# A change to a kernel

A Trainium2 kernel in raw Bass. Each change is traced through the code before it is run; then its result is given, and at the end why.

## The inputs

From the reference program:

~~~python
D_MODEL = 1024
BATCH = 1
SEQ = 512
DEPTH = 1
D_MIX = D_MODEL
D_HG = D_MIX // 2
HG_HEAD_DIM = 128
HG_HEADS = D_HG // HG_HEAD_DIM
D_RG = D_MIX - D_HG
RG_BLOCKS = 8
RG_BLOCK_DIM = D_RG // RG_BLOCKS
RG_CONV_W = 4
RG_CONV_LEFT = RG_CONV_W // 2
RG_C = 8.0
D_FF = 2816
CHUNK = 64
EPS = 1e-6
N_MOD = 9
IN_COLS = 5 * D_HG + 2 * D_RG
kernel_name = "hymba_hgrn2_rglru_macaron_adaln"
~~~

The reference program's inputs, by name, type and shape:

~~~text
x: float32 [1, 512, 1024]
c: float32 [1, 1024]
w_ada: float32 [1, 1024, 9216]
b_ada: float32 [1, 9216]
ffn1_norm: float32 [1, 1024]
ffn1_w1: float32 [1, 1024, 2816]
ffn1_w3: float32 [1, 1024, 2816]
ffn1_w2: float32 [1, 2816, 1024]
mix_norm: float32 [1, 1024]
w_in: float32 [1, 1024, 3584]
hg_lb_fwd: float32 [2, 512]
hg_lb_bwd: float32 [2, 512]
hg_out_norm: float32 [1, 128]
rg_conv_w: float32 [1, 4, 512]
rg_conv_b: float32 [1, 512]
rg_wa_fwd: float32 [1, 8, 64, 64]
rg_ba_fwd: float32 [1, 512]
rg_wx_fwd: float32 [1, 8, 64, 64]
rg_bx_fwd: float32 [1, 512]
rg_lam_fwd: float32 [1, 512]
rg_wa_bwd: float32 [1, 8, 64, 64]
rg_ba_bwd: float32 [1, 512]
rg_wx_bwd: float32 [1, 8, 64, 64]
rg_bx_bwd: float32 [1, 512]
rg_lam_bwd: float32 [1, 512]
w_out: float32 [1, 1024, 1024]
ffn2_norm: float32 [1, 1024]
ffn2_w1: float32 [1, 1024, 2816]
ffn2_w3: float32 [1, 1024, 2816]
ffn2_w2: float32 [1, 2816, 1024]
final_norm: float32 [1024]
~~~

## The kernel

This version passes the check below. Parts that the changes do not touch are left out, as marked.

~~~python
from contextlib import ExitStack
import numpy as np
import concourse.bass as bass
from concourse import mybir
F32 = mybir.dt.float32
F32R = mybir.dt.float32r
U8 = mybir.dt.uint8
ALU = mybir.AluOpType
ACT = mybir.ActivationFunctionType
P = 128
T = 512
D = 1024
FF = 2816
KD = D // P
KF = FF // P
TC = T // P
HEADS = 4
RT = 4
N_MOD = 9
EPS = 1e-6
UNIT = KD * P
HALF_UNITS = KF // 2
PAIR_UNITS = HALF_UNITS - 4
LEVELS = (64, 32, 16, 8, 4, 2, 1)
U_FFN1 = 0
U_MIX = U_FFN1 + 3 * KF
N_Z = 28
U_OUT = U_MIX + N_Z
U_FFN2 = U_OUT + 8
N_UNITS = U_FFN2 + 3 * KF
Z_UNITS = ([("v", 0), ("v", 1)] + [("rx", i) for i in range(4)] + [("v", 2), ("v", 3)]
# ... lines 32 to 34 left out
EVACS = [sum(w != "v" for w, _ in Z_UNITS[:m + 1]) for m in range(len(Z_UNITS))]
TANH_MIN = -1.0 + 2.0 ** -24
OUT_BLOCKS = ([(k, o) for k in range(6) for o in range(4)] + [(k, o) for k in range(5) for o in (4, 5)]
              + [(k, o) for k in (6, 7) for o in range(4)] + [(k, o) for k in (5, 6, 7) for o in (4, 5)]
              + [(k, o) for o in (6, 7) for k in range(KD)])
Z_COLUMN = {"q": 0, "f": 512, "b": 1024, "v": 1536, "g": 2048, "rx": 2560, "gate": 3072}
MODS = ("sc1", "sh1", "g1", "sh2", "sc2", "g2", "sh3", "sc3", "g3")
MOD_AT = {"sh1": 0, "sc1": 1, "g1": 2, "sh2": 3, "sc2": 4, "g2": 5, "sh3": 6, "sc3": 7, "g3": 8}
VEC = {}
_at = 0
for _name, _n in (("c", 8), ("b_ada", 72), ("norm0", 8), ("norm1", 8), ("norm2", 8), ("norm3", 8),
                  ("lb", 16), ("hg_norm", 1), ("conv_w", 16), ("conv_b", 4), ("ba", 8), ("bx", 8), ("lam", 8)):
    VEC[_name] = _at
    _at += _n
N_VEC = _at
def build(nc, xt, wu, wada, vecs_in, bd_in, consts_in, out):
    with ExitStack() as ctx:
        place = [nc.sbuf_base + (-nc.sbuf_base) % 64]
        def at(name, shape, dt, offset):
            n = int(np.prod(shape[1:])) * (1 if dt == U8 else 4)
            return nc.alloc_sbuf_tensor_at(name, shape, dt, offset=offset), offset + (n + 63) // 64 * 64
        def sb(name, shape, dt=F32):
            t, place[0] = at(name, shape, dt, place[0])
            return t
        def sem(name):
            return ctx.enter_context(nc.semaphore(name))
# ... lines 61 to 66 left out
        wlo = sb("wlo", [P, 2, UNIT], F32R)
        vecs = sb("vecs", [P, N_VEC])
        ident = sb("ident", [P, P])
        ones = sb("ones", [P, P])
        epst = sb("epst", [P, 1])
        cs = sb("cs", [P, KD])
        mods = sb("mods", [P, N_MOD * KD])
        scale = sb("scale", [P, 3 * KD])
        gates = sb("gates", [P, 3 * KD])
# ... lines 76 to 83 left out
        arena = place[0]
        off = arena
        ghi, off = at("ghi", [P, KF, T], F32R, off)
        glo, off = at("glo", [P, KF, T], F32R, off)
        sq, off = at("sq", [P, 4, T], F32, off)
        silu_sb, off = at("silu_sb", [P, T], F32, off)
        g32, off = at("g32", [P, T], F32, off)
        ada, off = at("ada", [P, 4, D], F32, off)
        acc, off = at("acc", [P, D], F32, off)
        fin, off = at("fin", [P, D], F32, off)
        outt, _ = at("outt", [P, KD, T], F32, arena)
        yhi, _ = at("yhi", [P, KD, T], F32R, h_at)
        ylo, _ = at("ylo", [P, KD, T], F32R, h_at + KD * T * 4)
        off = arena
        vn, off = at("vn", [P, TC, T], F32, off)
        pt, off = at("pt", [P, TC * TC, P], F32, off)
        w3, off = at("w3", [P, 2, 3, T], F32, off)
        cum, off = at("cum", [P, 2, 2, T], F32, off)
        dif, off = at("dif", [P, 2, 2, T], F32, off)
        dec, off = at("dec", [P, 2, 2, T], F32, off)
        qk, off = at("qk", [P, 2, 2, T], F32, off)
        lg, off = at("lg", [P, 2 * 517], F32, off)
        far, off = at("far", [P, 4, P], F32, off)
        tot, off = at("tot", [P, 2, TC], F32, off)
        etot, off = at("etot", [P, 2, 2, TC], F32, off)
        lgend, off = at("lgend", [P, TC], F32, off)
        masks, off = at("masks", [P, 7, P], U8, off)
        resets, off = at("resets", [P, T], F32, off)
        osb, osq = tmp[:, 0, :], tmp[:, 1, :]
        sg, off = at("sg", [P, HEADS, T], F32, off)
        xc, off = at("xc", [P, RT, T], F32, off)
        rxp, off = at("rxp", [P, RT, T + 4], F32, off)
        hr, _ = at("hr", [P, RT, T], F32, off - RT * (T + 4) * 4)
        gg, _ = at("gg", [P, RT, T], F32, off)
        ra, off = at("ra", [P, RT, T], F32, off)
        on, _ = at("on", [P, HEADS, T], F32, off)
        rt, off = at("rt", [P, RT, T], F32, off)
        ri, off = at("ri", [P, RT, T], F32, off)
        mask_f = dif[:].rearrange("p a l t -> p (a l t)")[:, 0:7 * P]
        a2 = tmp
        bd, off = at("bd", [P, 4, RT, P], F32, off)
        psum = ctx.enter_context(nc.psum_tensor("psum", [P, 8, T], F32))
        bank = [psum[:, b, :] for b in range(8)]
        modp = psum[:, 5, 0:8]
        def sums(n):
            return bank[(6, 6, 0, 6, 7)[n]][:, 0:TC]
        def rb(n):
            return bank[(7, 7, 1, 7, 7)[n]]
        vecs_loaded, x_loaded, mix_loaded = sem("vecs_loaded"), sem("x_loaded"), sem("mix_loaded")
        ada_first = [sem(f"ada_first{i}") for i in range(4)]
        ada_loaded = [sem(f"ada_loaded{i}") for i in range(4)]
        raw_loaded = [sem(f"raw_loaded{i}") for i in range(2)]
        hi_done, lo_done, unit_used = sem("hi_done"), sem("lo_done"), sem("unit_used")
        ones_set, cs_done, small_done = sem("ones_set"), sem("cs_done"), sem("small_done")
        ada_added, mod_summed, mod_ready = sem("ada_added"), sem("mod_summed"), sem("mod_ready")
        cols_ready = sem("cols_ready")
        sq_done, sq_added, sq_used = sem("sq_done"), sem("sq_added"), sem("sq_used")
        rms_done, rinv_done = sem("rms_done"), sem("rinv_done")
        rb_done, htmp_done = sem("rb_done"), sem("htmp_done")
        hhi_done, hlo_done = sem("hhi_done"), sem("hlo_done")
        zq_done, gelu_done = sem("zq_done"), sem("gelu_done")
        silu_done, gate_prod, ghi_done, glo_done = sem("silu_done"), sem("gate_prod"), sem("ghi_done"), sem("glo_done")
        x_ready, out_ready, stored = sem("x_ready"), sem("out_ready"), sem("stored")
        masks_set = sem("masks_set")
        v_copied, z_evac, rxp_zero = sem("v_copied"), sem("z_evac"), sem("rxp_zero")
        conv_step, xc_ready = sem("conv_step"), sem("xc_ready")
        gates_summed, gate_evac, tanh_done, a_done = sem("gates_summed"), sem("gate_evac"), sem("tanh_done"), sem("a_done")
        a2_done, one_a2, root_done = sem("a2_done"), sem("one_a2"), sem("root_done")
        rg_step, rg_scanned = sem("rg_step"), sem("rg_scanned")
        clamped, k_done, ln_done = sem("clamped"), sem("k_done"), sem("ln_done")
        cum_step, cum_ready, tot_ready, etot_done = sem("cum_step"), sem("cum_ready"), sem("tot_ready"), sem("etot_done")
        dif_done, dec_done, qk_done, far_done = sem("dif_done"), sem("dec_done"), sem("qk_done"), sem("far_done")
        scored, blk_copied, blk_masked = sem("scored"), sem("blk_copied"), sem("blk_masked")
        pv_done, osb_done, osq_done, osum_done = sem("pv_done"), sem("osb_done"), sem("osq_done"), sem("osum_done")
        orms_done, orinv_done, orb_done = sem("orms_done"), sem("orinv_done"), sem("orb_done")
        on_step, on_done, yrg_done, yhi_done, y_ready = (sem("on_step"), sem("on_done"), sem("yrg_done"),
                                                         sem("yhi_done"), sem("y_ready"))
        def vec(name, i=0, n=1):
            return vecs[:, VEC[name] + i:VEC[name] + i + n]
        def mod(name, i=0, n=1):
            m = MODS.index(name) * KD + i
            return mods[:, m:m + n]
        SHIFT = ("sh1", "sh2", "sh3")
        STEPS = 4 + len(LEVELS)
        STEPS_AT = ([[0], [1, 2]] + [[g + 1] for g in range(2, 10)],
                    [[0, 1], [2], [3, 4], [5, 6], [7], [8, 9], [10]])
        QG_COUNT = {z: 1 + sum(w in "qg" for w, _ in Z_UNITS[:m]) for m, z in enumerate(Z_UNITS) if z[0] in "qg"}
        def gate_bank(dr, ct):
            return 6 - 4 * (dr and ct % 2)
        def evac_wait(eng, h, s):
            if s < 4:
                eng.wait_ge(blk_copied, 4 * h + s + 1)
            else:
                eng.wait_ge(blk_masked, (STEPS - 4) * h + s - 3)
        def step_before(h, s, n):
            g = STEPS * h + s - n
            return (g // STEPS, g % STEPS) if g >= 0 else None
        block = ctx.enter_context(nc.Block())
        @block.sync
        def _(sp_):
            sp_.dma_start(vecs[:], vecs_in).then_inc(vecs_loaded, 16)
            sp_.dma_start(ident[:], consts_in[:, 0:P]).then_inc(vecs_loaded, 16)
            for k in range(4):
                sp_.dma_start(ada[:, k, :], wada[k]).then_inc(ada_first[k], 16)
            for i in range(2):
                n = KD // 2
                sp_.dma_start(x[:, n * i:n * i + n, :], xt[T * i:T * i + T].rearrange("(d p) t -> p d t", p=P)
                              ).then_inc(x_loaded, 16)
            for k in range(4, 16):
                sp_.wait_ge(ada_added, k - 3)
                sp_.dma_start(ada[:, k % 4, :], wada[k]).then_inc(ada_first[k % 4], 16)
            for u in range(2):
                sp_.dma_start(raw[:, u, :], wu[u]).then_inc(raw_loaded[u], 16)
            with sp_.Fori(1, N_UNITS // 2) as j:
                for s in range(2):
# ... lines 199 to 206 left out
        def _(pool):
            def add_squares(n, part):
                if part == 0:
                    pool.wait_ge(sq_done, KD * n + 4)
                    nc.gpsimd.tensor_tensor(sq[:, 0:2, :], sq[:, 0:2, :], sq[:, 2:4, :], ALU.add).then_inc(sq_added, 1)
                    pool.wait_ge(sq_added, 4 * n + 1)
                    nc.gpsimd.tensor_tensor(sq[:, 0, :], sq[:, 0, :], sq[:, 1, :], ALU.add).then_inc(sq_added, 1)
                else:
                    pool.wait_ge(sq_done, KD * n + 6)
                    nc.gpsimd.tensor_tensor(sq[:, 0, :], sq[:, 0, :], sq[:, 1, :], ALU.add).then_inc(sq_added, 1)
                    pool.wait_ge(sq_done, KD * n + 7)
                    pool.wait_ge(sq_added, 4 * n + 3)
                    nc.gpsimd.tensor_tensor(sq[:, 0, :], sq[:, 0, :], sq[:, 2, :], ALU.add).then_inc(sq_added, 1)
            add_squares(0, 0)
            add_squares(0, 1)
            for k in range(8):
                pool.wait_ge(ada_added, 13 + k)
                pool.dma_start(ada[:, k % 4, :], wada[16 + k]).then_inc(ada_loaded[k % 4], 16)
                if k == 3:
                    for u in range(2):
                        pool.wait_ge(hi_done, u + 1)
                        nc.gpsimd.tensor_tensor(wlo[:, u, :], raw[:, u, :], whi[:, u, :], ALU.subtract
                                                ).then_inc(lo_done, 1)
            with pool.Fori(3, N_MOD) as j:
                for k in range(8):
                    pool.wait_ge(ada_added, 8 * j + (k - 3))
                    pool.dma_start(ada[:, k % 4, :], wada[bass.ds(8 * j + k, 1)].rearrange("a p n -> p (a n)")
                                   ).then_inc(ada_loaded[k % 4], 16)
            add_squares(1, 0)
            add_squares(1, 1)
            pool.wait_ge(unit_used, U_MIX)
            pool.wait_ge(sq_used, 3 * 2)
            pool.dma_start(bd[:], bd_in).then_inc(mix_loaded, 16)
            pool.dma_start(mask_f, consts_in[:, P + T:P + T + 7 * P]).then_inc(mix_loaded, 16)
            pool.dma_start(resets[:], consts_in[:, P:P + T]).then_inc(mix_loaded, 16)
            def square_a(dr, ct):
                gi = RT * dr + ct
                pool.wait_ge(a_done, gi + 1)
                if gi >= 2:
                    pool.wait_ge(one_a2, gi - 1)
                nc.gpsimd.tensor_tensor(a2[:, ct % 2, :], ra[:, ct, :], ra[:, ct, :], ALU.mult).then_inc(a2_done, 1)
            for ct in range(RT):
                square_a(0, ct)
            pool.wait_ge(masks_set, 1)
            for h in range(HEADS):
                p = h % 2
                pool.wait_ge(tot_ready, 2 * (h + 1))
                if h:
                    pool.wait_ge(dec_done, 9 * h)
                nc.gpsimd.tensor_tensor(dif[:, 1].rearrange("p l (c t) -> p l c t", c=TC),
                                        tot[:].unsqueeze(3).broadcast_to([P, 2, TC, P]),
                                        cum[:, p].rearrange("p l (c t) -> p l c t", c=TC),
                                        ALU.subtract).then_inc(dif_done, 1)
                for i, hw in enumerate(LEVELS):
                    e = i + 2
                    if e > 2:
                        pool.wait_ge(dec_done, 9 * h + e - 1)
                    c5 = cum[:, p].rearrange("p l (n two w) -> p l n two w", two=2, w=hw)
                    d5 = dif[:, e % 2].rearrange("p l (n two w) -> p l n two w", two=2, w=hw)
# ... lines 266 to 278 left out
        def _(act):
            def hi(j, slot):
                act.wait_ge(raw_loaded[slot], 16 * (j + 1))
                if not (isinstance(j, int) and j == 0):
                    act.wait_ge(unit_used, 2 * j + (slot - 1))
                nc.scalar.activation(whi[:, slot, :], raw[:, slot, :], ACT.Copy).then_inc(hi_done, 1)
            def hi_u(u):
                if u < N_UNITS:
                    hi(u // 2, u % 2)
            def square(n, d):
                if n == 0:
                    act.wait_ge(x_loaded, 16 * 2)
                else:
                    act.wait_ge(x_ready, KD * (n - 1) + d + 1)
                if d >= 4:
                    act.wait_ge(sq_used, 3 * n + 1)
                elif n:
                    act.wait_ge(sq_used, 3 * n)
                nc.scalar.activation(sq[:, d % 4, :], x[:, d, :], ACT.Square).then_inc(sq_done, 1)
            def root(n):
                act.wait_ge(sq_used, 3 * (n + 1))
                nc.scalar.activation(rms[:], sums(n), ACT.Sqrt, bias=epst[:], scale=1.0 / D).then_inc(rms_done, 1)
            def h_upper(n):
                if n == 0:
                    act.wait_ge(mod_ready, 2)
                for d in range(KD):
                    act.wait_ge(htmp_done, KD * n + d + 1)
                    nc.scalar.activation(hhi[:, d, :], tmp[:, d % 2, :], ACT.Identity,
                                         bias=mod(SHIFT[n], d)).then_inc(hhi_done, 1)
            def up_step(n, f, fp, i):
                j = (U_FFN1, U_FFN2)[n] // 2 + 2 * i + fp
                hi(j + 1, 0)
                act.wait_ge(unit_used, 2 * j + 1)
                if not (isinstance(f, int) and KF * n + f == 0):
                    act.wait_ge(gate_prod, f + KF * n)
                nc.scalar.activation(silu_sb[:], bank[fp], ACT.Silu).then_inc(silu_done, 1)
                hi(j + 1, 1)
                act.wait_ge(gate_prod, f + (KF * n + 1))
                nc.scalar.activation(ghi[:, bass.ds(f, 1), :].rearrange("p a t -> p (a t)"), g32[:],
                                     ACT.Copy).then_inc(ghi_done, 1)
            def ffn_up(n):
                for fp in range(2):
                    up_step(n, fp, fp, 0)
                nc.scalar.preload_act_table(ACT.Silu)
                with act.Fori(1, KF // 2) as i:
                    for fp in range(2):
                        up_step(n, 2 * i + fp, fp, i)
            def ffn_down(n):
                norm = (1, 3)[n]
                u0 = (U_FFN1, U_FFN2)[n] + 2 * KF
                nc.scalar.preload_act_table(ACT.Sqrt)
                for half in range(2):
                    u = u0 + HALF_UNITS * half
                    hi_u(u + 2)
                    if half:
                        for d in range(4):
                            square(norm, d)
                    with act.Fori(0, (PAIR_UNITS if half else HALF_UNITS - 1) // 2) as i:
                        for s in range(2):
                            v = u + 3 + s
                            hi(i + v // 2, v % 2)
                for d in range(4, KD):
                    if d < 7:
                        hi_u(u + PAIR_UNITS + d - 2)
                    square(norm, d)
                root(norm)
                hi_u(u + HALF_UNITS + 1)
            act.wait_ge(vecs_loaded, 32)
            nc.scalar.activation(cs[:], vec("c", 0, 8), ACT.Silu).then_inc(cs_done, 1)
            act.wait_ge(small_done, 1)
            nc.scalar.activation(small[:, 32:40], small[:, 32:40], ACT.Exp).then_inc(cs_done, 1)
# ... lines 350 to 362 left out
            def z_bank(m):
                act.wait_ge(unit_used, U_MIX + m + 1)
                return bank[m % 2]
# ... lines 366 to 402 left out
            def gate_post(dr, ct):
                gi = RT * dr + ct
                act.wait_ge(gates_summed, gi + 1)
                if dr:
                    act.wait_ge(rg_scanned, ct + 1)
                nc.scalar.activation(ra[:, ct, :], bank[gate_bank(dr, ct)], ACT.Tanh, bias=half_b[:, gi:gi + 1],
                                     scale=0.5).then_inc(gate_evac, 1)
                nc.scalar.activation(ri[:, ct, :], bank[gate_bank(dr, ct) + 1], ACT.Tanh, bias=half_b[:, 8 + gi:9 + gi],
                                     scale=0.5).then_inc(gate_evac, 1)
                act.wait_ge(gate_evac, 2 * gi + 1)
                nc.scalar.activation(rt[:, ct, :], ra[:, ct, :], ACT.Tanh, bias=sp4[:, gi:gi + 1],
                                     scale=sp4[:, gi:gi + 1]).then_inc(tanh_done, 1)
            def rg_exp(dr, ct):
                gi = RT * dr + ct
                act.wait_ge(tanh_done, gi + 1)
                nc.scalar.activation(ra[:, ct, :], ra[:, ct, :], ACT.Exp, bias=nsp4[:, gi:gi + 1],
                                     scale=nsp4[:, gi:gi + 1]).then_inc(a_done, 1)
            def rg_root(dr):
                for ct in range(RT):
                    act.wait_ge(one_a2, RT * dr + ct + 1)
                    nc.scalar.activation(rt[:, ct, :], rt[:, ct, :], ACT.Sqrt).then_inc(root_done, 1)
# ... lines 424 to 452 left out
            def o_copy(h):
                act.wait_ge(pv_done, h + 1)
                if h == 0:
                    act.wait_ge(one_a2, 2 * RT)
                if h:
                    act.wait_ge(on_done, h)
                    act.wait_ge(osum_done, h)
                nc.scalar.activation(osb, bank[6], ACT.Copy).then_inc(osb_done, 1)
                nc.scalar.activation(osq, bank[6], ACT.Square).then_inc(osq_done, 1)
            def o_root(h):
                act.wait_ge(osum_done, h + 1)
                nc.scalar.activation(rms[:], sums(4), ACT.Sqrt, bias=epst[:],
                                     scale=1.0 / P).then_inc(orms_done, 1)
            def gelu(k):
                act.wait_ge(z_evac, EVACS[zi[("gate", k)]])
                nc.scalar.activation(gg[:, k, :], gg[:, k, :], ACT.Gelu_apprx_tanh).then_inc(gelu_done, 1)
            def y_upper(k):
                if k < RT:
                    act.wait_ge(yrg_done, k + 1)
                else:
                    act.wait_ge(on_done, k - 3)
                act.wait_ge(unit_used, U_OUT)
                src = hr[:, k, :] if k < RT else on[:, k - RT, :]
                nc.scalar.activation(yhi[:, k, :], src, ACT.Copy).then_inc(yhi_done, 1)
# ... lines 477 to 555 left out
        def _(dve):
            def lo(j, slot):
                dve.wait_ge(hi_done, 2 * j + (slot + 1))
                nc.vector.tensor_tensor(wlo[:, slot, :], raw[:, slot, :], whi[:, slot, :],
                                        ALU.subtract).then_inc(lo_done, 1)
            def lo_u(u):
                if u < N_UNITS:
                    lo(u // 2, u % 2)
            def ada_add(j, k):
                if isinstance(j, int) and j < 2:
                    dve.wait_ge(ada_first[k % 4], 32 * j + 16 * (k // 4 + 1))
                else:
                    dve.wait_ge(ada_loaded[k % 4], 32 * j + (16 * (k // 4 + 1) - 64))
                if not (isinstance(j, int) and j == 0 and k == 0):
                    dve.wait_ge(ada_added, 8 * j + k)
                dst = acc
                if k == 7:
                    dst = fin
                    if not (isinstance(j, int) and j == 0):
                        dve.wait_ge(mod_summed, 1 * j)
                if k == 0:
                    nc.vector.tensor_scalar(dst[:], ada[:, k % 4, :], cs[:, k:k + 1], None,
                                            ALU.mult).then_inc(ada_added, 1)
                else:
                    nc.vector.scalar_tensor_tensor(dst[:], ada[:, k % 4, :], cs[:, k:k + 1], acc[:], ALU.mult,
                                                   ALU.add).then_inc(ada_added, 1)
            def mod_bias(j):
                dve.wait_ge(mod_summed, j + 1)
                nc.vector.tensor_tensor(mods[:, bass.ds(8 * j, 8)], modp, vecs[:, bass.ds(8 * j + VEC["b_ada"], 8)],
                                        ALU.add).then_inc(mod_ready, 1)
            def rms_inverse(n, done, r_done):
                dve.wait_ge(done, n + 1)
                nc.vector.reciprocal(rinv[:], rms[:]).then_inc(r_done, 1)
            def h_split(n):
                dve.wait_ge(rb_done, n + 1)
                dve.wait_ge(cols_ready, 2 * n + 1)
                for d in range(KD + 1):
                    if n == 0 and d == 1:
                        mod_bias(1)
                        dve.wait_ge(mod_ready, 2)
                    if d < KD:
                        if d >= 2:
                            dve.wait_ge(hlo_done, KD * n + d - 1)
                        nc.vector.scalar_tensor_tensor(tmp[:, d % 2, :], x[:, d, :], scale[:, KD * n + d:KD * n + d + 1],
                                                       rb(n), ALU.mult, ALU.mult).then_inc(htmp_done, 1)
                    if d:
                        dve.wait_ge(hhi_done, KD * n + d)
                        nc.vector.scalar_tensor_tensor(hlo[:, d - 1, :], tmp[:, (d - 1) % 2, :], mod(SHIFT[n], d - 1),
                                                       hhi[:, d - 1, :], ALU.add, ALU.subtract).then_inc(hlo_done, 1)
            def up_step(n, f, fp, i, mod_j=None):
                j = (U_FFN1, U_FFN2)[n] // 2 + 2 * i + fp
                ks = range(4 * fp, 4 * fp + 4) if mod_j is not None else ()
                lo(j + 1, 0)
                for k in ks[0:2]:
                    ada_add(mod_j, k)
                dve.wait_ge(unit_used, 2 * j + 2)
                dve.wait_ge(silu_done, f + (KF * n + 1))
                if not (isinstance(f, int) and KF * n + f == 0):
                    dve.wait_ge(glo_done, f + KF * n)
                nc.vector.tensor_tensor(g32[:], silu_sb[:], bank[2 + fp], ALU.mult).then_inc(gate_prod, 1)
                lo(j + 1, 1)
                dve.wait_ge(ghi_done, f + (KF * n + 1))
                nc.vector.tensor_tensor(glo[:, bass.ds(f, 1), :].rearrange("p a t -> p (a t)"), g32[:],
                                        ghi[:, bass.ds(f, 1), :].rearrange("p a t -> p (a t)"),
                                        ALU.subtract).then_inc(glo_done, 1)
                for k in ks[2:4]:
                    ada_add(mod_j, k)
            def update(n, d, src):
                if n == 1:
                    dve.wait_ge(unit_used, U_OUT + max(OUT_BLOCKS.index((KD - 1, d)) // 8 + 1, 5 + (d > 1)))
                else:
                    dve.wait_ge(unit_used, (U_FFN1, U_FFN2)[n // 2] + 2 * KF + HALF_UNITS
                                + (0 if d < 4 else PAIR_UNITS + d - 3))
                nc.vector.scalar_tensor_tensor(x[:, d, :], src, gates[:, KD * n + d:KD * n + d + 1], x[:, d, :],
                                               ALU.mult, ALU.add).then_inc(x_ready, 1)
            def columns(n):
                g, sc = ("g1", "g2", "g3")[n], ("sc2", "sc3")[n] if n < 2 else None
                dve.wait_ge(mod_ready, N_MOD)
                nc.vector.tensor_scalar(gates[:, KD * n:KD * n + KD], mod(g, 0, KD), (0.5, 1.0, 0.5)[n], None,
                                        ALU.mult).then_inc(cols_ready, 1)
                if sc:
                    nc.vector.scalar_tensor_tensor(scale[:, KD * (n + 1):KD * (n + 2)], mod(sc, 0, KD), 1.0,
                                                   vec(f"norm{n + 1}", 0, KD), ALU.add, ALU.mult).then_inc(cols_ready, 1)
            def ffn_down(n):
                branch, u0 = (0, 2)[n], (U_FFN1, U_FFN2)[n] + 2 * KF
                columns(branch)
                dve.wait_ge(cols_ready, (3, 6)[n])
                for half in range(2):
                    u = u0 + HALF_UNITS * half
                    lo_u(u + 2)
                    if n == 0 and half == 0:
                        small_values()
                    if half:
                        for d in range(4):
                            update(branch, d, bank[4 + d])
                    with dve.Fori(0, (PAIR_UNITS if half else HALF_UNITS - 1) // 2) as i:
                        for s in range(2):
                            v = u + 3 + s
                            lo(i + v // 2, v % 2)
                for d in range(4, KD):
                    if d < 7:
                        lo_u(u + PAIR_UNITS + d - 2)
                    update(branch, d, bank[d - 4])
                rms_inverse((1, 3)[n], rms_done, rinv_done)
                lo_u(u + HALF_UNITS + 1)
# ... lines 661 to 664 left out
            def step(ins):
                chain[0] += 1
                ins.then_inc(cum_step, 1)
                dve.wait_ge(cum_step, chain[0])
# ... lines 669 to 703 left out
            for k in range(8):
                ada_add(0, k)
            for k in range(8):
                ada_add(1, k)
                if k == 3:
                    mod_bias(0)
                if k == 4:
                    rms_inverse(0, rms_done, rinv_done)
            dve.wait_ge(mod_ready, 1)
            nc.vector.scalar_tensor_tensor(scale[:, 0:KD], mod("sc1", 0, KD), 1.0, vec("norm0", 0, KD), ALU.add,
                                           ALU.mult).then_inc(cols_ready, 1)
            h_split(0)
            for fp in range(2):
                up_step(0, fp, fp, 0, 2)
            with dve.Fori(1, 7) as i:
                for fp in range(2):
                    up_step(0, 2 * i + fp, fp, i, i + 2)
                mod_bias(i + 1)
            for fp in range(2):
                up_step(0, 14 + fp, fp, 7)
            mod_bias(8)
            with dve.Fori(8, KF // 2) as i:
                for fp in range(2):
                    up_step(0, 2 * i + fp, fp, i)
            ffn_down(0)
            h_split(1)
            zi = {u: m for m, u in enumerate(Z_UNITS)}
            nc.vector.memset(rxp[:, :, 0:2], 0.0).then_inc(rxp_zero, 1)
            nc.vector.memset(rxp[:, :, 2 + T:4 + T], 0.0).then_inc(rxp_zero, 1)
            conv = [0]
            def convolve(ct):
# ... lines 735 to 748 left out
            def one_minus_a2(dr, ct):
                dve.wait_ge(a2_done, RT * dr + ct + 1)
                nc.vector.scalar_tensor_tensor(rt[:, ct, :], a2[:, ct % 2, :], 1.0, rt[:, ct, :], ALU.add,
                                               ALU.mult).then_inc(one_a2, 1)
            rg = [0]
            def recur(dr, ct):
                def rstep(ins):
                    rg[0] += 1
                    ins.then_inc(rg_step, 1)
                    dve.wait_ge(rg_step, rg[0])
# ... lines 759 to 768 left out
            def z_post(m):
                what, i = Z_UNITS[m]
                lo_u(U_MIX + m + 2)
                if what in "qg":
                    dst = w3[:, i % 2, 1, :] if what == "q" else sg[:, i, :]
                    dve.wait_ge(z_evac, EVACS[m])
                    nc.vector.scalar_tensor_tensor(dst, dst, 1.0, bank[m % 2], ALU.add, ALU.mult).then_inc(zq_done, 1)
                if what in "fb":
                    t = w3[:, i % 2, 2 * "fb".index(what), :]
                    dve.wait_ge(z_evac, EVACS[m])
                    nc.vector.tensor_scalar(t, t, TANH_MIN, None, ALU.max).then_inc(clamped, 1)
# ... lines 780 to 822 left out
            def decay_far(h):
                dve.wait_ge(qk_done, 10 * h + 2)
                dve.wait_ge(etot_done, h + 1)
                for i, (e, lane, c, by) in enumerate(((0, 0, 3, 2), (1, 0, 0, 1), (1, 1, 0, 1), (0, 1, 3, 2))):
                    ins = nc.vector.tensor_scalar(far[:, i, :], qk[:, e, lane, c * P:(c + 1) * P],
                                                  etot[:, h % 2, lane, by:by + 1], None, ALU.mult)
                ins.then_inc(far_done, 1)
            def far_scores(h):
                decayed(h, 0)
                decayed(h, 1)
                decay_far(h)
            def mask_in_block(h, s):
                dve.wait_ge(scored, STEPS * h + s + 1)
                if s == 4:
                    dve.wait_ge(blk_copied, 4 * h + 4)
                else:
                    dve.wait_ge(blk_masked, 7 * h + s - 4)
                nc.vector.copy_predicated(pt[:, 0:16:5, :], masks[:, s - 4:s - 3, :].broadcast_to([P, TC, P]),
                                          bank[4 + (STEPS * h + s) % 2].rearrange("p (b t) -> p b t", b=TC)
                                          ).then_inc(blk_masked, 1)
            def o_norm(h):
                dve.wait_ge(orb_done, h + 1)
                dve.wait_ge(osb_done, h + 1)
                nc.vector.scalar_tensor_tensor(on[:, h, :], osb, half_gain, rb(4), ALU.mult,
                                               ALU.mult).then_inc(on_step, 1)
                dve.wait_ge(on_step, h + 1)
                nc.vector.tensor_tensor(on[:, h, :], on[:, h, :], sg[:, h, :], ALU.mult).then_inc(on_done, 1)
            def y_rg(k):
                dve.wait_ge(gelu_done, k + 1)
                dve.wait_ge(rg_scanned, RT + k + 1)
                nc.vector.scalar_tensor_tensor(hr[:, k, :], hr[:, k, :], 0.5, gg[:, k, :], ALU.mult,
                                               ALU.mult).then_inc(yrg_done, 1)
            def y_lower(k):
                dve.wait_ge(yhi_done, k + 1)
                src = hr[:, k, :] if k < RT else on[:, k - RT, :]
                nc.vector.tensor_tensor(ylo[:, k, :], src, yhi[:, k, :], ALU.subtract).then_inc(y_ready, 1)
# ... lines 859 to 951 left out
        def _(pe):
            def three(dst, slot, col, rhi, rlo, start, stop):
                a, b = whi[:, slot, col:col + P], wlo[:, slot, col:col + P]
                nc.tensor.matmul(dst, a, rhi, start=start, stop=False)
                nc.tensor.matmul(dst, a, rlo, start=False, stop=False)
                return nc.tensor.matmul(dst, b, rhi, start=False, stop=stop)
            def up_step(n, f, fp, i):
                j = (U_FFN1, U_FFN2)[n] // 2 + 2 * i + fp
                if isinstance(f, int) and f == 0:
                    for t in range(KD + 2):
                        for s, k in ((0, t), (1, t - 2)):
                            if not 0 <= k < KD:
                                continue
                            if k == 0:
                                pe.wait_ge(lo_done, 2 * j + 1 + s)
                            if s == 0:
                                pe.wait_ge(hlo_done, KD * (0, 2)[n] + k + 1)
                            ins = three(bank[2 * s], s, k * P, hhi[:, k, :], hlo[:, k, :], k == 0, k == KD - 1)
                            if k == KD - 1:
                                ins.then_inc(unit_used, 1)
                    return
                for s in range(2):
                    pe.wait_ge(lo_done, 2 * j + (s + 1))
                    if not (isinstance(f, int) and f < 2) or n:
                        pe.wait_ge((silu_done, gate_prod)[s], f + (KF * n - 1))
                    for k in range(KD):
                        ins = three(bank[2 * s + fp], s, k * P, hhi[:, k, :], hlo[:, k, :], k == 0, k == KD - 1)
                    ins.then_inc(unit_used, 1)
            def mod_sum(j):
                pe.wait_ge(ada_added, 8 * j + 8)
                if not (isinstance(j, int) and j == 0):
                    pe.wait_ge(mod_ready, 1 * j)
                for t in range(KD):
                    ins = nc.tensor.matmul(modp[:, t:t + 1], fin[:, t * P:(t + 1) * P], ones[:, 0:1], start=True,
                                           stop=True)
                ins.then_inc(mod_summed, 1)
            def down_unit(half, slot, rhs, first, last, wait_for):
                wait_for()
                for t in range(2):
                    rhi, rlo = rhs(t)
                    for d in range(4):
                        ins = three(bank[(4, 0)[half] + d], slot, (4 * t + d) * P, rhi, rlo, first and t == 0,
                                    last and t == 1)
                ins.then_inc(unit_used, 1)
            def rhs_of(k):
                return lambda t: tuple(g[:, bass.ds(k + t, 1), :].rearrange("p a t -> p (a t)") for g in (ghi, glo))
            def ffn_down(n):
                u0 = (U_FFN1, U_FFN2)[n] + 2 * KF
                for half in range(2):
                    u = u0 + HALF_UNITS * half
                    def wait_for(u=u, half=half):
                        pe.wait_ge(lo_done, u + 1)
                        if half == 0:
                            pe.wait_ge(glo_done, KF * n + 2)
                            pe.wait_ge(mod_ready, N_MOD)
                        else:
                            pe.wait_ge(glo_done, KF * n + KF)
                    down_unit(half, u % 2, rhs_of(0), True, False, wait_for)
                    with pe.Fori(0, (PAIR_UNITS - 1 if half else HALF_UNITS - 3) // 2) as i:
                        for s in range(2):
                            v = u + 1 + s
                            def wait_in(v=v, s=s, half=half):
                                pe.wait_ge(lo_done, 2 * i + (v + 1))
                                if half == 0:
                                    pe.wait_ge(glo_done, 4 * i + (KF * n + 4 + 2 * s))
                            down_unit(half, v % 2, rhs_of(4 * i + (2 + 2 * s)), False, False, wait_in)
                    if half == 0:
                        for s in range(2):
                            v = u + HALF_UNITS - 2 + s
                            def wait_last(v=v, s=s):
                                pe.wait_ge(lo_done, v + 1)
                                pe.wait_ge(glo_done, KF * n + KF - 2 + 2 * s)
                            down_unit(0, v % 2, rhs_of(KF - 4 + 2 * s), False, s == 1, wait_last)
                norm_sums((1, 3)[n], 0)
                for d in range(4):
                    v = u0 + HALF_UNITS + PAIR_UNITS + d
                    pe.wait_ge(lo_done, v + 1)
                    for k in range(8):
                        rhi, rlo = rhs_of(KF - 8 + k)(0)
                        ins = three(bank[d], v % 2, k * P, rhi, rlo, False, k == 7)
                    ins.then_inc(unit_used, 1)
            def norm_sums(n, part):
                if part == 0 and n:
                    pe.wait_ge(x_ready, KD * (n - 1) + 4)
                if part < 2:
                    pe.wait_ge(sq_added, 4 * n + 2 + 2 * part)
                else:
                    pe.wait_ge(sq_done, KD * n + 8)
                slot = (0, 0, 3)[part]
                for c in range(TC):
                    ins = nc.tensor.matmul(sums(n)[:, c:c + 1], sq[:, slot, c * P:(c + 1) * P], ones[:, 0:1],
                                           start=(part == 0 and c == 0), stop=(part == 2), skip_group_check=True)
                ins.then_inc(sq_used, 1)
            def keep_busy(b, n):
                for _ in range(n):
                    nc.tensor.matmul(bank[b][:, 0:P], ident[:], ones[:], start=True, stop=True)
            def norm_turn(n, b):
                norm_sums(n, 1)
                keep_busy(b, 3)
                norm_sums(n, 2)
                keep_busy(b, 5)
                norm_rb(n)
                if n < 3:
                    keep_busy(b, 11)
            def spread_roots(dst):
                for c in range(TC):
                    ins = nc.tensor.matmul(dst[:, c * P:(c + 1) * P], rinv[:, c:c + 1].broadcast_to([P, P]), ident[:],
                                           start=True, stop=True)
                return ins
            def norm_rb(n):
                pe.wait_ge(rinv_done, n + 1)
                spread_roots(rb(n)).then_inc(rb_done, 1)
# ... lines 1064 to 1067 left out
            norm_sums(0, 0)
            mod_sum(0)
            keep_busy(4, 7)
            norm_sums(0, 1)
            norm_sums(0, 2)
            keep_busy(4, 3)
            norm_rb(0)
            keep_busy(4, 8)
            mod_sum(1)
            keep_busy(4, 8)
            for fp in range(2):
                up_step(0, fp, fp, 0)
            with pe.Fori(1, 8) as i:
                up_step(0, 2 * i, 0, i)
                mod_sum(i + 1)
                up_step(0, 2 * i + 1, 1, i)
            with pe.Fori(8, KF // 2) as i:
                for fp in range(2):
                    up_step(0, 2 * i + fp, fp, i)
            ffn_down(0)
            norm_turn(1, 5)
            zi = {u: m for m, u in enumerate(Z_UNITS)}
            def z_half(m, part):
                u = U_MIX + m
                what, i = Z_UNITS[m]
                if part == 0:
                    pe.wait_ge(lo_done, u + 1)
                if what == "v":
                    k = 2 * i + part
                    if i == 0:
                        pe.wait_ge(hlo_done, KD + k + 1)
                    elif part == 0:
                        pe.wait_ge(hlo_done, KD + 2 * i + 2)
                    a, b = (w[:, u % 2, part * T:(part + 1) * T] for w in (whi, wlo))
# ... lines 1102 to 1117 left out
            def z_unit(m):
                z_half(m, 0)
                z_half(m, 1)
            def gate_sums(dr, ct):
                gi = RT * dr + ct
                pe.wait_ge(xc_ready, ct + 1)
                pe.wait_ge(mix_loaded, 48)
                if gi:
                    pe.wait_ge(gate_evac, 2 * (gi - (dr and ct > 0)))
                if dr:
                    pe.wait_ge(v_copied, 2)
                for w in range(2):
                    ins = nc.tensor.matmul(bank[gate_bank(dr, ct) + w], bd[:, 2 * dr + w, ct, :], xc[:, ct, :],
                                           start=True, stop=True)
                ins.then_inc(gates_summed, 1)
            def scores(h, s):
# ... lines 1134 to 1139 left out
                QF, KB, KF_, QB = qk[:, 0, 0, :], qk[:, 0, 1, :], qk[:, 1, 0, :], qk[:, 1, 1, :]
                def c(a, i):
                    return a[:, i * P:(i + 1) * P]
# ... lines 1143 to 1171 left out
            def o_sums(h):
                pe.wait_ge(osq_done, h + 1)
                if h:
                    pe.wait_ge(on_done, h)
                for c in range(TC):
                    ins = nc.tensor.matmul(sums(4)[:, c:c + 1], osq[:, c * P:(c + 1) * P], ones[:, 0:1], start=True,
                                           stop=True)
                ins.then_inc(osum_done, 1)
            def o_rb(h):
                pe.wait_ge(orinv_done, h + 1)
                spread_roots(rb(4)).then_inc(orb_done, 1)
# ... lines 1183 to 1238 left out
def _block_units(w, blocks):
    b = w.reshape(-1, P, KD, P).transpose(0, 2, 1, 3)
    k, o = (np.array(v) for v in zip(*blocks))
    return b[k, o].reshape(-1, 8, P, P).transpose(0, 2, 1, 3).reshape(-1, P, UNIT)
def _col_units(w):
    n = w.shape[1] // P
    return w.reshape(KD, P, n, P).transpose(2, 1, 0, 3).reshape(n, P, UNIT)
def _cols(v):
    return np.ascontiguousarray(v).reshape(-1, P).T
def layout(inputs):
    i = {k: np.asarray(v) for k, v in inputs.items()}
    units = []
    down = ([(k, o) for k in range(KF) for o in range(4)] + [(k, o) for k in range(2 * PAIR_UNITS) for o in range(4, KD)]
            + [(k, o) for o in range(4, KD) for k in range(2 * PAIR_UNITS, KF)])
    def ffn(w1, w3, w2):
        units.append(np.stack([_col_units(w1), _col_units(w3)], axis=1).reshape(2 * KF, P, UNIT))
        units.append(_block_units(w2, down))
    ffn(i["ffn1_w1"][0], i["ffn1_w3"][0], i["ffn1_w2"][0])
    w_in = i["w_in"][0]
    v = w_in[:, Z_COLUMN["v"]:Z_COLUMN["v"] + T].reshape(4, 2, P, T).transpose(0, 2, 1, 3).reshape(4, P, UNIT)
    z = _col_units(w_in)
    units.append(np.stack([v[t] if what == "v" else z[Z_COLUMN[what] // P + t] for what, t in Z_UNITS]))
    w_out = i["w_out"][0]
    units.append(_block_units(np.concatenate([w_out[T:], w_out[:T]]), OUT_BLOCKS))
    ffn(i["ffn2_w1"][0], i["ffn2_w3"][0], i["ffn2_w2"][0])
    order = [MOD_AT[m] for m in MODS]
    wada = i["w_ada"][0].reshape(KD, P, N_MOD, D).transpose(2, 0, 1, 3)[order].reshape(N_MOD * KD, P, D)
    vecs = [_cols(i["c"][0]), _cols(i["b_ada"][0].reshape(N_MOD, D)[order].reshape(-1)),
            _cols(i["ffn1_norm"][0]), _cols(i["mix_norm"][0]), _cols(i["ffn2_norm"][0]), _cols(i["final_norm"]),
            _cols(i["hg_lb_fwd"][0]), _cols(i["hg_lb_bwd"][0]), _cols(i["hg_lb_fwd"][1]), _cols(i["hg_lb_bwd"][1]),
            _cols(i["hg_out_norm"][0]), _cols(i["rg_conv_w"][0].reshape(-1)), _cols(i["rg_conv_b"][0])]
    for a, b in (("rg_ba_fwd", "rg_ba_bwd"), ("rg_bx_fwd", "rg_bx_bwd"), ("rg_lam_fwd", "rg_lam_bwd")):
        vecs += [_cols(i[a][0]), _cols(i[b][0])]
    bd = np.zeros((P, 4, RT, P), np.float32)
    for w, name in enumerate(("rg_wa_fwd", "rg_wx_fwd", "rg_wa_bwd", "rg_wx_bwd")):
        for n in range(8):
            o = 64 * (n % 2)
            bd[o:o + 64, w, n // 2, o:o + 64] = i[name][0, n]
    xor = np.arange(P)[:, None] ^ np.arange(P)[None, :]
    mask = np.stack([xor < w for w in (64, 32, 16, 8, 4, 2, 1)], axis=1).astype(np.float32)
    resets = np.ones((P, T), np.float32)
    resets[:, ::P] = 0.0
    return {
        "xt": np.ascontiguousarray(i["x"][0].T), "wu": np.ascontiguousarray(np.concatenate(units)),
        "wada": np.ascontiguousarray(wada), "vecs": np.ascontiguousarray(np.concatenate(vecs, axis=1)),
        "bd": bd, "consts": np.concatenate([np.eye(P, dtype=np.float32), resets, mask.reshape(P, 7 * P)], axis=1),
    }
def kernel(**inputs):
    import concourse.bacc as bacc
    from concourse.bass_utils import run_bass_kernel_spmd
    nc = bacc.Bacc("TRN2", target_bir_lowering=False, num_devices=1)
    arrays = layout(inputs)
    aps = [nc.dram_tensor(n, a.shape, mybir.dt.from_np(a.dtype), kind="ExternalInput").ap() for n, a in arrays.items()]
    out = nc.dram_tensor("out", (D, T), F32, kind="ExternalOutput").ap()
    build(nc, *aps, out)
    r = run_bass_kernel_spmd(nc, [arrays], core_ids=[0])
    return np.ascontiguousarray(r.results[0]["out"].T)[None]
~~~

## The check

Each version is built for the chip and then run in the instruction-level simulator with its race detector on. The run must end, and the outputs must be finite and agree with the reference within bounds. A version can fail by a data race, a semaphore race, a deadlock, NaN or inf, wrong values, a read of memory that it has not written, or a refusal by the build. The simulator fills memory that was never written with NaN and refuses most reads of bytes that still belong to an earlier tile.

## Change 1, to the kernel above

~~~diff
--- before.py
+++ after.py
@@ -47,7 +47,7 @@
     VEC[_name] = _at
     _at += _n
 N_VEC = _at
-def build(nc, xt, wu, wada, vecs_in, bd_in, consts_in, out):
+def build(nc, xt, wu, wada, c_rows, vecs_in, bd_in, consts_in, out):
     with ExitStack() as ctx:
         place = [nc.sbuf_base + (-nc.sbuf_base) % 64]
         def at(name, shape, dt, offset):
@@ -90,6 +90,9 @@
         g32, off = at("g32", [P, T], F32, off)
         ada, off = at("ada", [P, 4, D], F32, off)
         acc, off = at("acc", [P, D], F32, off)
+        products, _ = at("products", [P, D], F32, off - D * 4)
+        csr, _ = at("csr", [P, D], F32, off)
+        modt, _ = at("modt", [P, 2 * KD], F32, off + D * 4)
         fin, off = at("fin", [P, D], F32, off)
         outt, _ = at("outt", [P, KD, T], F32, arena)
         yhi, _ = at("yhi", [P, KD, T], F32R, h_at)
@@ -137,6 +140,7 @@
         ones_set, cs_done, small_done = sem("ones_set"), sem("cs_done"), sem("small_done")
         ada_added, mod_summed, mod_ready = sem("ada_added"), sem("mod_summed"), sem("mod_ready")
         cols_ready = sem("cols_ready")
+        c_loaded, csr_done = sem("c_loaded"), sem("csr_done")
         sq_done, sq_added, sq_used = sem("sq_done"), sem("sq_added"), sem("sq_used")
         rms_done, rinv_done = sem("rms_done"), sem("rinv_done")
         rb_done, htmp_done = sem("rb_done"), sem("htmp_done")
@@ -221,6 +225,9 @@
             add_squares(0, 1)
             for k in range(8):
                 pool.wait_ge(ada_added, 13 + k)
+                if k == 4:
+                    pool.wait_ge(mod_summed, 2)
+                    pool.dma_start(csr[:], c_rows).then_inc(c_loaded, 16)
                 pool.dma_start(ada[:, k % 4, :], wada[16 + k]).then_inc(ada_loaded[k % 4], 16)
                 if k == 3:
                     for u in range(2):
@@ -312,6 +319,9 @@
                 if not (isinstance(f, int) and KF * n + f == 0):
                     act.wait_ge(gate_prod, f + KF * n)
                 nc.scalar.activation(silu_sb[:], bank[fp], ACT.Silu).then_inc(silu_done, 1)
+                if isinstance(f, int) and KF * n + f == 0:
+                    act.wait_ge(c_loaded, 16)
+                    nc.scalar.activation(csr[:], csr[:], ACT.Silu).then_inc(csr_done, 1)
                 hi(j + 1, 1)
                 act.wait_ge(gate_prod, f + (KF * n + 1))
                 nc.scalar.activation(ghi[:, bass.ds(f, 1), :].rearrange("p a t -> p (a t)"), g32[:],
@@ -562,27 +572,35 @@
                 if u < N_UNITS:
                     lo(u // 2, u % 2)
             def ada_add(j, k):
-                if isinstance(j, int) and j < 2:
-                    dve.wait_ge(ada_first[k % 4], 32 * j + 16 * (k // 4 + 1))
-                else:
-                    dve.wait_ge(ada_loaded[k % 4], 32 * j + (16 * (k // 4 + 1) - 64))
-                if not (isinstance(j, int) and j == 0 and k == 0):
+                dve.wait_ge(ada_first[k % 4], 32 * j + 16 * (k // 4 + 1))
+                if not (j == 0 and k == 0):
                     dve.wait_ge(ada_added, 8 * j + k)
                 dst = acc
                 if k == 7:
                     dst = fin
-                    if not (isinstance(j, int) and j == 0):
-                        dve.wait_ge(mod_summed, 1 * j)
+                    if j:
+                        dve.wait_ge(mod_summed, j)
                 if k == 0:
                     nc.vector.tensor_scalar(dst[:], ada[:, k % 4, :], cs[:, k:k + 1], None,
                                             ALU.mult).then_inc(ada_added, 1)
                 else:
                     nc.vector.scalar_tensor_tensor(dst[:], ada[:, k % 4, :], cs[:, k:k + 1], acc[:], ALU.mult,
                                                    ALU.add).then_inc(ada_added, 1)
+            def ada_row(j, k):
+                dve.wait_ge(ada_loaded[k % 4], 32 * j + (16 * (k // 4 + 1) - 64))
+                if isinstance(j, int) and j == 2:
+                    dve.wait_ge(csr_done, 1)
+                    dve.wait_ge(mod_summed, 2)
+                nc.vector.tensor_tensor_reduce(products[:], ada[:, k % 4, :], csr[:], 1.0, 0.0, ALU.mult, ALU.add,
+                                               modt[:, k:k + 1]).then_inc(ada_added, 1)
             def mod_bias(j):
                 dve.wait_ge(mod_summed, j + 1)
                 nc.vector.tensor_tensor(mods[:, bass.ds(8 * j, 8)], modp, vecs[:, bass.ds(8 * j + VEC["b_ada"], 8)],
                                         ALU.add).then_inc(mod_ready, 1)
+            def mod_rows(j):
+                dve.wait_ge(ada_added, 8 * j + 8)
+                nc.vector.tensor_tensor(mods[:, bass.ds(8 * j, 8)], modt[:, 0:8],
+                                        vecs[:, bass.ds(8 * j + VEC["b_ada"], 8)], ALU.add).then_inc(mod_ready, 1)
             def rms_inverse(n, done, r_done):
                 dve.wait_ge(done, n + 1)
                 nc.vector.reciprocal(rinv[:], rms[:]).then_inc(r_done, 1)
@@ -607,7 +625,7 @@
                 ks = range(4 * fp, 4 * fp + 4) if mod_j is not None else ()
                 lo(j + 1, 0)
                 for k in ks[0:2]:
-                    ada_add(mod_j, k)
+                    ada_row(mod_j, k)
                 dve.wait_ge(unit_used, 2 * j + 2)
                 dve.wait_ge(silu_done, f + (KF * n + 1))
                 if not (isinstance(f, int) and KF * n + f == 0):
@@ -619,7 +637,7 @@
                                         ghi[:, bass.ds(f, 1), :].rearrange("p a t -> p (a t)"),
                                         ALU.subtract).then_inc(glo_done, 1)
                 for k in ks[2:4]:
-                    ada_add(mod_j, k)
+                    ada_row(mod_j, k)
             def update(n, d, src):
                 if n == 1:
                     dve.wait_ge(unit_used, U_OUT + max(OUT_BLOCKS.index((KD - 1, d)) // 8 + 1, 5 + (d > 1)))
@@ -715,14 +733,12 @@
             h_split(0)
             for fp in range(2):
                 up_step(0, fp, fp, 0, 2)
+            mod_rows(2)
             with dve.Fori(1, 7) as i:
                 for fp in range(2):
                     up_step(0, 2 * i + fp, fp, i, i + 2)
-                mod_bias(i + 1)
-            for fp in range(2):
-                up_step(0, 14 + fp, fp, 7)
-            mod_bias(8)
-            with dve.Fori(8, KF // 2) as i:
+                mod_rows(i + 2)
+            with dve.Fori(7, KF // 2) as i:
                 for fp in range(2):
                     up_step(0, 2 * i + fp, fp, i)
             ffn_down(0)
@@ -1077,11 +1093,7 @@
             keep_busy(4, 8)
             for fp in range(2):
                 up_step(0, fp, fp, 0)
-            with pe.Fori(1, 8) as i:
-                up_step(0, 2 * i, 0, i)
-                mod_sum(i + 1)
-                up_step(0, 2 * i + 1, 1, i)
-            with pe.Fori(8, KF // 2) as i:
+            with pe.Fori(1, KF // 2) as i:
                 for fp in range(2):
                     up_step(0, 2 * i + fp, fp, i)
             ffn_down(0)
@@ -1262,7 +1274,10 @@
     units.append(_block_units(np.concatenate([w_out[T:], w_out[:T]]), OUT_BLOCKS))
     ffn(i["ffn2_w1"][0], i["ffn2_w3"][0], i["ffn2_w2"][0])
     order = [MOD_AT[m] for m in MODS]
-    wada = i["w_ada"][0].reshape(KD, P, N_MOD, D).transpose(2, 0, 1, 3)[order].reshape(N_MOD * KD, P, D)
+    w = i["w_ada"][0]
+    head = w.reshape(KD, P, N_MOD, D).transpose(2, 0, 1, 3)[order[:2]].reshape(2 * KD, P, D)
+    rows = w.reshape(D, N_MOD, KD, P).transpose(1, 2, 3, 0)[order[2:]].reshape((N_MOD - 2) * KD, P, D)
+    wada = np.concatenate([head, rows])
     vecs = [_cols(i["c"][0]), _cols(i["b_ada"][0].reshape(N_MOD, D)[order].reshape(-1)),
             _cols(i["ffn1_norm"][0]), _cols(i["mix_norm"][0]), _cols(i["ffn2_norm"][0]), _cols(i["final_norm"]),
             _cols(i["hg_lb_fwd"][0]), _cols(i["hg_lb_bwd"][0]), _cols(i["hg_lb_fwd"][1]), _cols(i["hg_lb_bwd"][1]),
@@ -1280,7 +1295,8 @@
     resets[:, ::P] = 0.0
     return {
         "xt": np.ascontiguousarray(i["x"][0].T), "wu": np.ascontiguousarray(np.concatenate(units)),
-        "wada": np.ascontiguousarray(wada), "vecs": np.ascontiguousarray(np.concatenate(vecs, axis=1)),
+        "wada": np.ascontiguousarray(wada),
+        "c_rows": np.ascontiguousarray(np.broadcast_to(i["c"][0], (P, D))), "vecs": np.ascontiguousarray(np.concatenate(vecs, axis=1)),
         "bd": bd, "consts": np.concatenate([np.eye(P, dtype=np.float32), resets, mask.reshape(P, 7 * P)], axis=1),
     }
 def kernel(**inputs):
~~~

### Trace

1. The diff, hunk by hunk.
 - `build` gains `c_rows`.
 - New buffers: `products` at `off - D * 4`, `csr` at `off`, `modt` at `off + D * 4`, placed around `acc` and `fin`.
 - New semaphores `c_loaded` and `csr_done`.
 - Pool's first `ada` loop: at `k == 4`, a wait on `mod_summed` and the DMA into `csr`.
 - ACT `up_step`: at the very first step, a wait on `c_loaded` and an in-place Silu on `csr`.
 - DVE: `ada_add` only for j of 0 and 1; new `ada_row` (reads `ada`, `csr`; writes `products`, `modt`; raises `ada_added`); new `mod_rows` (reads `modt`; writes `mods`; raises `mod_ready`); `up_step` calls `ada_row`.
 - DVE main: `mod_rows(2)`, then a loop over 1..6 with `mod_rows(i + 2)`, then 7..10.
 - PE: `mod_sum` leaves the FFN loop, which becomes 1..10.
 - Host: `wada` units from 16 on become rows of output columns; `c_rows` is c broadcast to [128, 1024].

2. Placement. From the arena start: `ghi` and `glo` are 45056 bytes each, `sq` 8192, `silu_sb` and `g32` 2048 each, `ada` 16384, so `acc` starts at 118784 and ends at 122880. `products` is 118784..122880, exactly `acc`. `csr` is 122880..126976, exactly `fin`. `modt` is 126976..127040. The mixer layout ends with `bd` at 120000..128192, which is higher, so the peak does not grow. `bd` overlaps `modt`, but its DMA waits for `unit_used` at `U_MIX`, and PE's `ffn_down(0)` waits for `mod_ready` at `N_MOD` before that, which follows the last `mod_rows`. That overlap is closed.

3. Host arithmetic. `w.reshape(D, N_MOD, KD, P).transpose(1, 2, 3, 0)` gives [mod, block, column, row]. Unit 8j + k holds, on partition p, the 1024 weights of output column 128k + p. Multiplying by silu(c) along the row and summing gives that column's modulation in `modt[:, k]`, the same column layout as `mods`. `head` keeps the old layout for the first two. The dict order puts `c_rows` after `wada` and before `vecs`, as in the new signature. The numbers would be right.

4. Does the Silu of `csr` run after its data and before its reader? The intended chain is: Pool DMA into `csr`, `c_loaded` = 16, ACT Silu, `csr_done` = 1, DVE `ada_row(2, 0)`. The DMA overwrites `fin`, which PE reads in `mod_sum(1)`; `pool.wait_ge(mod_summed, 2)` covers that read. The bytes are written under the right name. The remaining question is whether Pool ever gets to issue the DMA.

5. Pool loop by hand. The counter `ada_added` has value 8 after `ada_add(0, *)` and 16 after `ada_add(1, *)`. Pool's trips:
 - k = 0: waits for 13, loads unit 16 into slot 0.
 - k = 1: waits for 14, loads unit 17.
 - k = 2: waits for 15, loads unit 18.
 - k = 3: waits for 16, loads unit 19 into slot 3, then computes `wlo` for units 0 and 1 after `hi_done`.
 - k = 4: `pool.wait_ge(ada_added, 13 + k)` waits for 17. Only after that line come `if k == 4:`, the wait for `mod_summed` and `pool.dma_start(csr[:], c_rows)`.
 The first four trips pass on increments from `ada_add`. The fifth needs a seventeenth increment.

6. Who makes increment 17? The DVE main sequence runs `ada_add(0, 0..7)` and `ada_add(1, 0..7)`, exactly 16 increments. The next call is in `up_step(0, fp, fp, 0, 2)` with fp = 0: `ks` is 0..3, `lo(j + 1, 0)` runs first, then `ada_row(2, 0)`. No other printed line raises `ada_added`. Thus 17 is the increment of `ada_row(2, 0)`.

7. What does `ada_row(2, 0)` wait for? `ada_loaded[0]` at 32*2 + 16 - 64 = 16, met by Pool's trip k = 0. Then `isinstance(j, int) and j == 2` is true, since `mod_j` is the Python 2, so it executes `dve.wait_ge(csr_done, 1)`. Its `mod_summed` wait at 2 would be met by `mod_sum(1)`.

8. Who raises `csr_done`? Only ACT's `nc.scalar.activation(csr[:], csr[:], ACT.Silu).then_inc(csr_done, 1)`, behind `act.wait_ge(c_loaded, 16)`. And `c_loaded` is raised only by the DMA of step 5, issued after Pool's wait for 17. The ring is:
 - Pool at `ada_added >= 17` holds back the `csr` DMA;
 - ACT at `c_loaded >= 16` holds back the Silu;
 - DVE at `csr_done >= 1` holds back increment 17.
 Could another queue supply the DMA? SP's printed lines load `vecs`, `ident`, `ada`, `x` and `raw`, and none names `csr` or `c_loaded`; the parameter `c_rows` appears in one DMA only. The left-out SP lines are untouched by the diff and cannot name a new semaphore. The ring stays closed, whatever the timing.

9. Do the engines reach those waits? DVE's `lo(1, 0)` needs `hi_done` at 3, from ACT's `hi(j + 1, 0)` at the start of its first `up_step`, which needs `unit_used` at 1. PE's first up step raises `unit_used` after `lo_done` 1 and 2, from Pool's k = 3 trip, and `hlo_done` from `h_split(0)`, none of which needs `csr`. ACT then passes its Silu into `silu_sb` at `unit_used` 1 and stops at `c_loaded`. All three arrive and stay.

10. Remaining places. `ada_row` writes all of `products` in every call and itself holds no wait on the previous one; a later load's gate covers only the row four earlier. `ada_row(3, 0)` rewrites `modt[:, 0:1]` without waiting for `mod_ready` of `mod_rows(2)`. These are same-engine pairs on VectorE; the Trainium skill's VectorE page warns that the DRAIN does not make a same-engine read-after-write safe, yet it does not say that for these write-after-write and write-after-read pairs. They stand as possible races, but `ada_row(3, 0)` is reached only after the stalled `ada_row(2, 0)`, and so is the second write of `products`.

11. Counts of the removed blocks. `mod_rows` for 2, then 3..8 gives seven increments, and with `mod_bias(0)` and `mod_bias(1)` makes 9, matching `N_MOD`. DVE's FFN trips are 0, 1..6, 7..10, eleven in all, as PE's are 0 and 1..10. No `mod_summed` beyond 2 is awaited any more. The operands of `tensor_tensor_reduce` are all in SBUF in fp32; its exact build rules are not shown by the skill.

12. Weighing. The ring of step 8 holds on every schedule and is met at the first FFN step, ahead of the reuse questions in step 10. The forecast is that Pool, ACT and DVE stop with `ada_added` at 16, `c_loaded` at 0 and `csr_done` at 0, and the run does not end.

Verdict before the run: it deadlocks (chance of passing: 2 in 100).

### Result

The version deadlocked.

~~~text
DeadlockException: Deadlock detected!
simulate(): machine quiescent with 41 timeline(s) still parked — deadlock:
  core 0 I-1530: parked on SemWait { wait: SyncWait { sync_type: semaphore, id: 124, ant_name: Some("csr_done"), wait_mode: sem_ge_imm, wait_value: Some(1), wait_reg: None }, receive_overhead_ns: 11 }
  core 0 I-208: parked on SemWait { wait: SyncWait { sync_type: semaphore, id: 119, ant_name: Some("ada_added"), wait_mode: sem_ge_imm, wait_value: Some(17), wait_reg: None }, receive_overhead_ns: 8 }
  core 0 I-2884: parked on SemWait { wait: SyncWait { sync_type: semaphore, id: 114, ant_name: Some("lo_done"), wait_mode: sem_ge_imm, wait_value: Some(4), wait_reg: None }, receive_overhead_ns: 29 }
~~~

## Trying a fix

Step 8 found this ring: ada_added parked at 17 is Pool ahead of the csr load, and csr_done parked at 1 is DVE in ada_row(2, 0). lo_done at 4 is PE waiting downstream. The csr load must precede Pool's wait for 17; step 10's unguarded reuses need waits.

~~~diff
--- before.py
+++ after.py
@@ -225,8 +225,8 @@
             add_squares(0, 1)
             for k in range(8):
-                pool.wait_ge(ada_added, 13 + k)
                 if k == 4:
                     pool.wait_ge(mod_summed, 2)
                     pool.dma_start(csr[:], c_rows).then_inc(c_loaded, 16)
+                pool.wait_ge(ada_added, 13 + k)
                 pool.dma_start(ada[:, k % 4, :], wada[16 + k]).then_inc(ada_loaded[k % 4], 16)
                 if k == 3:
@@ -589,4 +589,7 @@
             def ada_row(j, k):
                 dve.wait_ge(ada_loaded[k % 4], 32 * j + (16 * (k // 4 + 1) - 64))
+                dve.wait_ge(ada_added, 8 * j + k)
+                if k == 0:
+                    dve.wait_ge(mod_ready, 1 * j)
                 if isinstance(j, int) and j == 2:
                     dve.wait_ge(csr_done, 1)
~~~

The csr load now needs only mod_summed at 2, which PE raises after ada_added reaches 16, so the ring opens. The wait at 8j + k orders the products writes; mod_ready at j guards modt, and both counts are met by earlier DVE work. No space is added. The remaining risk is tensor_tensor_reduce itself, whose accumulated result and completion no run has yet tested. Chance of passing: 80 in 100.

The patched version passed the check.

The pass confirms that moving the `csr` load opens the ring; the patched version was not run on a chip. "Needs only mod_summed at 2" is false: the load also follows the `k == 3` trip, with `ada_added` at 16 and `hi_done` at 2. The two added waits were not tested alone, so "need waits" is unproven. They give up any overlap between successive `ada_row` calls; the change stays whole.

## Why change 1 failed

The deciding rule comes from the code: a ring of waits cannot open when each wait's sole producer stands behind another wait of the ring. Before the change the same Pool wait was safe, because `ada_add(2, 0)`, which gave the seventeenth increment, itself waited only for `ada_loaded[0]` at 16 and `ada_added` at 16, and neither these counts nor the waits ahead of it on DVE needed Pool's `k == 4` trip. A chip would hang too; the Trainium skill's page on debugging hangs lists unsatisfiable semaphore waits as a cause.

The trace in hindsight. The forecast was right. Steps 5 to 9 decided it, and they hold.

Step 10's two doubts were never reached in the failing run. The patched version guards both: `dve.wait_ge(ada_added, 8 * j + k)` stands before each write of `products`, and `dve.wait_ge(mod_ready, 1 * j)` before the first write of `modt` for each j. No run shows whether the checker would have flagged either without its wait.

Step 11's open point on `tensor_tensor_reduce` is settled for the build and the simulator: the patched version uses the line unchanged and passes. Step 8 inferred from left-out SP lines that the diff does not touch, and soundly.

To carry over. When a new load is placed in an existing loop behind that loop's wait, count which increment meets the wait, and check whether the instruction that gives it, or a wait ahead of that instruction on its engine, now needs the new load's data.
